# Two decoder layers: recurrent mixer and FFN, then attention and eight experts

A Trainium2 kernel in Tile, and a series of changes to it. Each change is traced through the code, then its result is given.

The kernel keeps the residual of 256 tokens in `xr` and runs a recurrent mixer, a dense FFN, attention and a routed layer of eight experts. In `experts`, `onehot` on the Vector engine writes `oh` and `ohs` for a batch of experts, `gather` multiplies `xr` by `ohs` into `xg`, and `back` transposes `oh` into `oT`. For each of four units, `hidden` streams weights from `W`, `turn` transposes the activations and `down` accumulates into the PSUM tile `dn`; `give_back` then scatters the result through `oT` and adds it to `xa`. Gathers and backs of the next batch and gives of the previous expert are interleaved between units as lists of closures. The scheduler derives the semaphores from tile accesses, and a tile whose tag has no free slot waits until the readers of an earlier tile of that tag are done.

## The kernel

This version passes the check below. Parts that the changes do not touch are left out, as marked.

~~~python
import itertools
import math
from contextlib import ExitStack
import numpy as np
import concourse.bass as bass
import concourse.bacc as bacc
import concourse.tile as tile
from concourse import mybir
from concourse.bass_utils import run_bass_kernel_spmd
F32 = mybir.dt.float32
F32R = mybir.dt.float32r
I32 = mybir.dt.int32
U8 = mybir.dt.uint8
AF = mybir.ActivationFunctionType
ALU = mybir.AluOpType
AX = mybir.AxisListType
PSUM = bass.MemoryType.PSUM
D = 1024
T = 256
NE = 8
FFN = 2816
ED = 3584
LAMBDA_INIT = 0.8 - 0.6 * math.exp(-0.3)
RMS_EPS = 1e-6
GN_EPS = 64e-5
C_DECAY = math.exp(-0.5)
NEG = -1.0e30
CAP = 96
CAPS = (96, 96, 96, 96, 96, 64, 64, 64)
BATCHES = ((0,), (5, 1), (2, 6), (3, 4), (7,))
UNITS = (256, 256, 256, 128)
NR3 = 2
PC = {}
# ... lines 34 to 39 left out
NPC = _n
CF = {"ident": (0, 128), "blk2": (128, 2), "iota8": (130, 8), "freq": (138, 8), "su": (146, 128),
      "ones": (274, 128), "blk": (402, 128), "iota": (530, 128), "caus": (658, 256), "id32": (914, 32)}
NCF = 946
NCF0 = 146
LEVELS = (1, 2, 4, 8, 16)
NCI = 256 + 32 * len(LEVELS)
def _shape_constants():
    p = np.arange(128)[:, None]
    j = np.arange(128)[None, :]
    cf = np.zeros((128, NCF), np.float32)
    def put(name, v):
        a, w = CF[name]
        cf[:, a:a + w] = v
    put("ident", p == j)
    put("su", p < j)
    put("ones", 1.0)
# ... lines 57 to 73 left out
PLAN = "hhhhhhhhhhhhhhhhhhhhhhhhaahhhhhhaahaahhaaahhhhahhhbbbahhabhhhhhhbhaa0hb0h0h0hhhhfbhcbbfhfbfb0fhfcfhfchhhhb0ffffhhchbcb1111hcfcc1fgchhfffchf1hhccgcgg1hdgdf0ddddggfddgdfc2222gg2dd22ddd333ggff333f3ggggooooonoooN"
PLAN2 = "qqqqqqqqqQQQkkkQQqkqkqqQQ0QQQ0QQqQ1QQQQ1QK0v22QqqkKqqqqQk13KvKv2vvvVKK3vv4w45K3vV654VwyyxyozoV75V6vwVxV67VV7xVzozo"
K_ORDER = (0, 2, 1, 3, 4, 6, 5, 7)
NWARM = 8
def body(tc, I, out, stop=None):
    nc = tc.nc
    V, S, G, PE = nc.vector, nc.scalar, nc.gpsimd, nc.tensor
    with ExitStack() as ctx:
        def pool(st, name, bufs, **k):
            return st.enter_context(tc.tile_pool(name=name, bufs=bufs, reuse_waits="tile", **k))
# ... lines 84 to 87 left out
        xr = resid.tile([128, 2, D], F32, name="x")
        for t in range(2):
            nc.sync.dma_start(xr[:, t, :], I["x"][:, t, :])
        cf = consts.tile([128, NCF], F32, name="cf")
        pc = consts.tile([128, NPC], F32, name="pc")
        ci = consts.tile([128, NCI], U8, name="ci")
        nc.sync.dma_start(cf[:, :NCF0], I["cf"][:, :NCF0])
        def C(name):
            a, w = CF[name]
            return cf[:, a:a + w]
        def P(name, i=None):
            a, w = PC[name]
            return pc[:, a:a + w] if i is None else pc[:, a + i:a + i + 1]
        ident = C("ident")
        def split(hi, lo, src, E=V):
            S.activation(hi, src, AF.Copy)
            E.tensor_tensor(lo, src, hi.bitcast(F32), op=ALU.subtract)
        wps = [pool(ctx, "wp", 3)] * 3
        nw = [0]
        def load(src, n=2048):
            pl, tag = raws[nraw[0] % len(raws)]
            raw = pl.tile([128, 2048], F32, name="raw", tag=tag)
            nraw[0] += 1
            nc.sync.dma_start(raw[:, :n], src)
            return raw
        def hi_lo():
            pl = wps[nw[0] % len(wps)]
            nw[0] += 1
            w = pl.tile([128, 2, 1024], F32R, name="w")
            return w[:, 0], w[:, 1]
        def wsplit(raw, i):
            hi, lo = hi_lo()
            split(hi, lo, raw[:, i * 1024:(i + 1) * 1024])
            return hi, lo
        def wtile(src, parts, n=2048):
            raw = load(src, n)
            return [wsplit(raw, i) for i in range(parts)]
        class Stream:
            def __init__(self, srcs):
                self.srcs, self.raws, self.used = iter(srcs), [], 0
            def load_to(self, n):
                while len(self.raws) < n:
                    self.raws.append(load(next(self.srcs)))
            def next(self):
                self.used += 1
                self.load_to(self.used)
                return self.raws[self.used - 1]
        def mm(o, l, r, start=True, stop=True):
            PE.matmul(o, l, r, start=start, stop=stop, skip_group_check=True)
        def mm3(o, lh, rh, start, stop):
            mm(o, lh[0], rh[0], start, False)
            mm(o, lh[0], rh[1], False, False)
            mm(o, lh[1], rh[0], False, stop)
        def mm6(prods, start, stop):
            for n, (o, l, r) in enumerate(prods):
                mm(o, l[0], r[0], start and all(o is not q[0] for q in prods[:n]), False)
                mm(o, l[1], r[0], False, False)
            for n, (o, l, r) in enumerate(prods):
                mm(o, l[0], r[1], False, stop and all(o is not q[0] for q in prods[n + 1:]))
        def rsqrt_steps(pl, x, n, name):
            y = pl.tile([128, n], I32, name=name + "y")
            t = pl.tile([128, n], F32, name=name + "t")
# ... lines 150 to 159 left out
        def result_of(g):
            while True:
                try:
                    next(g)
                except StopIteration as r:
                    return r.value
        def rsqrt(*a):
            return result_of(rsqrt_steps(*a))
        def x_part(hT, ps, tag, h, gain, ks=None):
            for k in (range(4 * h, 4 * h + 4, 2) if ks is None else ks):
                p = ps.tile([128, 2, T], F32, name=tag)
# ... lines 171 to 184 left out
        def sq_part(ss, h, junk):
            for t in range(2):
                S.activation(junk, xr[:, t, h * 512:(h + 1) * 512], AF.Square, accum_out=ss[:, h, t:t + 1])
        def rstd_steps(pl, ss, name):
            V.tensor_tensor(ss[:, 0, :], ss[:, 0, :], ss[:, 1, :], op=ALU.add)
            yield
            V.tensor_scalar(ss[:, 0, :], ss[:, 0, :], 1.0 / D, RMS_EPS, op0=ALU.mult, op1=ALU.add)
            yield
            return (yield from rsqrt_steps(pl, ss[:, 0, :], 2, name))
        def rstd(*a):
            return result_of(rstd_steps(*a))
        def add_half(acc, h):
            w = slice(h * 512, (h + 1) * 512)
            for t in range(2):
                V.tensor_tensor(xr[:, t, w], acc[t], xr[:, t, w], op=ALU.add)
# ... lines 200 to 208 left out
        def tok_mm(*a):
            run(tok_steps(*a))
        def run(g):
            for _ in g:
                pass
        def seq(*gens):
            for g in gens:
                yield from g
        def together(*gens):
            gens = list(gens)
            while gens:
                gens = [g for g in gens if next(g, g) is not g]
        def dump():
            nc.sync.dma_start(out.rearrange("(t p) d -> p t d", p=128), xr)
        hTp = pool(ctx, "hT", 1)
        def new_hT():
            return (hTp.tile([128, 8, T], F32R, name="hThi"), hTp.tile([128, 8, T], F32R, name="hTlo"))
        ssp = pool(ctx, "ssp", 2)
        with ExitStack() as st:
# ... lines 228 to 233 left out
            dp = one.tile([128, 72], F32, name="dp")
            _d = [0]
            def dcol(n):
                a = _d[0]
                _d[0] += n
                return dp[:, a:a + n]
            def affine(name, n, a, b=0.0):
                c = dcol(n)
                V.tensor_scalar(c, P(name), a, b, op0=ALU.mult, op1=ALU.add)
                return c
            start = ExitStack()
            start.enter_context(tc.manual_schedule())
            raw0 = raws[0][0].tile([128, 2048], F32, name="raw")
# ... lines 247 to 251 left out
            with tc.tile_pool(name="m_n", bufs=1) as tp:
                ss = ssp.tile([128, 2, 2], F32, name="ss")
                junk = tp.tile([128, 2, 512], F32, name="junk")
                xn = tp.tile([128, 2, D], F32, name="xn")
# ... lines 256 to 267 left out
                p = psw.tile([128, 128], F32, name="pw")
# ... lines 269 to 281 left out
                pk = [(psc if k % 2 else pse).tile([128, 2, T], F32, name="pc" if k % 2 else "pe") for k in range(4)]
# ... lines 283 to 304 left out
            def load_w(i):
                wq[i] = wtile(I["w_in"][i], 2)
            def proj(i):
# ... lines 308 to 310 left out
                p = psw.tile([128, T], F32, name="pw")
# ... lines 312 to 320 left out
            lora = one.tile([128, 3, 512], F32, name="lora")
            nc.sync.dma_start(lora, I["lora"])
            nc.sync.dma_start(cf[:, NCF0:], I["cf"][:, NCF0:])
            with tc.tile_pool(name="m_ci", bufs=1) as tp:
                ci32 = tp.tile([128, NCI], I32, name="ci32")
# ... lines 326 to 332 left out
            zero = one.tile([128, 128], F32, name="zero")
            V.memset(zero, 0.0)
            def shifted(dst, p, i):
                S.activation(dst, p, AF.Copy, scale=omu[:, i:i + 1])
                V.scalar_tensor_tensor(dst[:, 1:], p[:, :T - 1], P("mu", i), dst[:, 1:],
                                       op0=ALU.mult, op1=ALU.add)
# ... lines 339 to 342 left out
            for i in range(4):
                t_ = ab.tile([128, 2, 2, 2, 2, 128], F32, name=f"AB{i}")
                G.memset(t_, 0.0)
                ABs.append(t_)
                t_ = ab.tile([128, 4, 128], F32, name=f"G{i}")
                G.memset(t_, 0.0)
                Gs.append(t_)
            for i in range(2):
                t_ = ab.tile([128, len(LEVELS), 4, 32], F32, name=f"X{i}")
# ... lines 352 to 354 left out
                t_ = ab.tile([64, 4, 64], F32, name=f"R64{i}")
# ... lines 356 to 371 left out
            wa = one.tile([128, T], F32, name="wa")
            xg = one.tile([128, T], F32, name="xg")
            def low_rank():
                p = [psw.tile([128, T], F32, name="pw") for _ in range(2)]
# ... lines 376 to 391 left out
            gw = one.tile([128, 2, 4, 128], F32, name="gw")
            yT = (one.tile([128, 8, T], F32R, name="yThi"), one.tile([128, 8, T], F32R, name="yTlo"))
            osb = one.tile([128, 2, 8, 64], F32, name="osb")
            mask = ci[:, 0:256][:, None, :].to_broadcast([128, 2, 256])
            st_ = [{} for _ in range(4)]
            def elem(hp):
                d = st_[hp]
                cs = slice(hp * 128, (hp + 1) * 128)
                k0 = wk.tile([128, T], F32, name="k0")
                shifted(k0, (yield from proj(2 + 3 * hp)), 6 + hp)
                r0 = wk.tile([128, T], F32, name="r0")
                shifted(r0, (yield from proj(3 + 3 * hp)), 2 + hp)
                v0 = wk.tile([128, T], F32, name="v0")
                shifted(v0, (yield from proj(4 + 3 * hp)), 10 + hp)
                pd = pse.tile([128, 2, T], F32, name="pe")
                mm(pd[:, 0, :], lora[:, 0, cs], wa)
                mm(pd[:, 1, :], lora[:, 1, cs], wa)
                ta = wk.tile([128, T], F32, name="ta", bufs=1)
                w = wk.tile([128, T], F32, name="tmp")
# ... lines 411 to 414 left out
                Wc = wk.tile([128, 2, 129], F32, name="Wc", bufs=1)
                Wi = wk.tile([128, 2, 128], F32, name="Wi", bufs=1)
                mid = wk.tile([128, 3], F32, name="mid", bufs=4)
# ... lines 418 to 426 left out
                sq = wk.tile([128, T], F32, name="tmp")
                S.activation(sq, k0, AF.Square, scale=P("k_k", hp))
                pn = pse.tile([128, 2, T], F32, name="pe")
# ... lines 430 to 432 left out
                kss = wk.tile([128, 4], F32, name="kss")
                V.tensor_scalar(kss, pn[:, 0, 0:4], 1e-24, None, op0=ALU.max)
                rn = rsqrt(wk, kss, 4, "kn")
                rnb = wk.tile([128, 4, 64], F32, name="rnb", bufs=1)
                S.activation(rnb, rn[:, :, None].to_broadcast([128, 4, 64]), AF.Copy)
                pn = pse.tile([128, 2, T], F32, name="pe")
# ... lines 439 to 441 left out
                kk = wk.tile([128, 2, 128], F32, name="kk", bufs=1)
# ... lines 443 to 445 left out
                ar = wk.tile([128, 2, 2, 128], F32, name="ar", bufs=4)
                V.scalar_tensor_tensor(ar[:, 0], kk, -1.0, Wc[:, :, 0:128], op0=ALU.mult, op1=ALU.mult)
                V.tensor_tensor(ar[:, 1], r0.rearrange("p (a b) -> p a b", a=2), Wc[:, :, 1:], op=ALU.mult)
                bw = wk.tile([128, 2, 128], F32, name="bw")
# ... lines 450 to 452 left out
                tk = wk.tile([128, T], F32, name="tmp")
                S.activation(tk, ta, AF.Identity, scale=kah[:, hp:hp + 1], bias=okah[:, hp:hp + 1])
                V.tensor_tensor(k0, k0, tk, op=ALU.mult)
                kw = wk.tile([128, 2, 128], F32, name="kw")
                V.tensor_tensor(kw, k0.rearrange("p (a b) -> p a b", a=2), Wi, op=ALU.mult)
                yield
                qb = wk.tile([128, T], F32, name="tmp")
                V.scalar_tensor_tensor(qb, r0, P("r_k", hp), k0, op0=ALU.mult, op1=ALU.mult)
                pb = pse.tile([128, 2, T], F32, name="pe")
                mm(pb[:, 0, :], C("blk"), qb)
                b_ = one.tile([128, T], F32, name=f"bon{hp}")
# ... lines 464 to 466 left out
            def ptile(hp):
                return psi[hp % 2].tile([128, 4, 128], F32, name="pi")
            def ctile():
                return psc.tile([128, 4, 128], F32, name="pc")
            def scores(hp):
                d = st_[hp]
                bw, kw, ar, v0 = d["bw"], d["kw"], d["ar"], d["v0"]
                AB = ABs[hp]
# ... lines 475 to 487 left out
                tok = ab.tile([128, 4, 128], F32, name="tok", bufs=4)
# ... lines 489 to 491 left out
            def inverse(hp):
# ... lines 493 to 495 left out
                def blk(i, n=32):
                    return slice(i * n, (i + 1) * n)
                def AT(c, rows, cols):
                    return ABs[hp][rows, 0, c // 2, c % 2, 0, cols]
                def blocks_mm(lhs, rhs):
                    p = ptile(hp)
                    for c in range(4):
                        for i in range(4):
                            mm(p[blk(i), c, 0:32], lhs(c, blk(i)), rhs(c, blk(i)))
                    return p[:, :, 0:32]
                R = None
                for n in range(nl):
                    Xp = blocks_mm(lambda c, b: AT(c, b, b), lambda c, b: id32[b] if n == 0 else R[b, c, :])
                    om = ci[:, 256 + 32 * n:288 + 32 * n][:, None, :].to_broadcast([128, 4, 32])
                    X = Xs[q][:, n]
# ... lines 511 to 514 left out
                    else:
                        Rp = blocks_mm(lambda c, b: Gm[b, c, :], lambda c, b: X[b, c, :])
                        R = wk.tile([128, 4, 32], F32, name=f"R{q}", bufs=1)
                        S.activation(R, Rp, AF.Copy)
                    Gm = wk.tile([128, 4, 32], F32, name=f"Gm{q}", bufs=1)
# ... lines 520 to 529 left out
                X = wk.tile([128, 4, 32], F32, name=f"R{q}", bufs=1)
# ... lines 531 to 546 left out
                X = wk.tile([128, 4, 64], F32, name=f"X64{q}", bufs=1)
# ... lines 548 to 554 left out
            def chain(hp):
                d = st_[hp]
                AB = ABs[hp]
                tok, ar, mid, Gf = d["tok"], d["ar"], d["mid"], Gs[hp]
                Sb = None
                for t in range(2):
# ... lines 561 to 567 left out
                    xs = wk.tile([128, 128], F32, name="xs", bufs=4)
# ... lines 569 to 574 left out
                    sa = wk.tile([128, 128], F32, name="sa", bufs=4)
# ... lines 576 to 578 left out
                    if t == 0:
                        mm(px[:, 2, :], tok[:, 3, :], vt, True, False)
                        mm(px[:, 2, :], tok[:, 2, :], sa, False, True)
                        Sb = wk.tile([128, 128], F32, name="Sb")
# ... lines 583 to 597 left out
            def gnorm(hp):
                o4 = osb[:, :, 2 * hp:2 * hp + 4, :]
                st8 = wk.tile([128, 2, 2, 4], F32, name="gst")
# ... lines 601 to 603 left out
                o2 = wk.tile([128, 2, 4, 64], F32, name="o2", bufs=1)
# ... lines 605 to 611 left out
                pg = pse.tile([128, 2, T], F32, name="pe")
# ... lines 613 to 616 left out
                pu = pse.tile([128, 2, T], F32, name="pe")
                for q in range(2):
                    mm(pu[:, q, :], lora[:, 2, (hp + q) * 128:(hp + q + 1) * 128], xg)
                for q in range(2):
                    hq = hp + q
                    y_ = wk.tile([128, T], F32, name="tmp")
# ... lines 623 to 626 left out
            hv_ = one.tile([128, 4, T], F32, name="hv")
            def lru(j):
                xc = wk.tile([128, T], F32, name="xc", bufs=1)
                tav = wk.tile([128, T], F32, name="tav", bufs=1)
                txv = wk.tile([128, T], F32, name="txv", bufs=1)
                av = wk.tile([128, T], F32, name="av", bufs=1)
# ... lines 633 to 638 left out
                pgt = psw.tile([128, 2, T], F32, name="pw")
# ... lines 640 to 645 left out
                a2 = wk.tile([128, T], F32, name="tmp2")
# ... lines 647 to 654 left out
            def lru_gate(*js):
              for j in js:
                p = yield from proj(18 + j)
                g2 = wk.tile([128, T], F32, name="tmp2")
# ... lines 659 to 667 left out
            ss1 = ssp.tile([128, 2, 2], F32, name="ss")
            def out_half(kh):
                for h in range(2):
                    acc = [psw.tile([128, 512], F32, name="pw") for _ in range(2)]
                    yield from tok_steps(acc, yT, range(4 * kh, 4 * kh + 4), wtile(I["w_out"][2 * h + kh], 2), True, True)
                    add_half(acc, h)
                    if kh == 1:
                        x_part(hT1, pse, "pe", h, "ln1")
                        sq_part(ss1, h, wk.tile([128, 512], F32, name="o2", bufs=1))
            ch = [chain(hp) for hp in range(4)]
            def heads():
                yield from low_rank()
                wt1.append(wsplit(raw1, 1))
                for hp in range(4):
                    yield from elem(hp)
                    yield from scores(hp)
                    if hp == 0:
                        nc.sync.dma_start(gw, I["gates"])
            def tail(g, name):
                yield from g
            def norm_of(hp):
                gnorm(hp)
                yield
# ... lines 691 to 754 left out
        def expert_weights():
            def rows(m, r, u):
                per = 8 if m == "m_gu" else 4
                e = ranks[r]
                for i in range(per * u, per * u + (per if UNITS[u] == 256 else per // 2)):
                    yield I[m][e, i] if isinstance(e, int) else I[m][bass.ds(e, 1), i].rearrange("e p n -> (e p) n")
            last = None
            for r in itertools.chain(*BATCHES):
                for u in range(len(UNITS)):
                    yield from rows("m_gu", r, u)
                    if last:
                        yield from rows("m_down", *last)
                    last = r, u
            yield from rows("m_down", *last)
# ... lines 769 to 772 left out
        def tables():
            rows = tabp.tile([128, 5, 64], F32, name="rows")
            nc.scalar.dma_start(rows, I["rows"].broadcast_to([128, 5, 64]))
            posi = tabp.tile([128, 2], I32, name="posi")
            nc.scalar.dma_start(posi, I["pos"])
            posf = tabp.tile([128, 2], F32, name="posf")
            V.tensor_copy(posf, posi)
            ang = tabp.tile([128, 2, 8], F32, name="ang")
            for t in range(2):
                V.tensor_scalar(ang[:, t, :], C("freq"), posf[:, t:t + 1], None, op0=ALU.mult)
            rk = tabp.tile([128, 2, 8], F32, name="rk")
            MAGIC = 12582912.0
# ... lines 785 to 792 left out
            sn = tabp.tile([128, 2, 8], F32, name="sn")
            cn = tabp.tile([128, 2, 8], F32, name="cn")
# ... lines 795 to 798 left out
            tab = tabp.tile([128, 2, 4, 2, 8], F32, name="tab")
# ... lines 800 to 804 left out
            dots = tabp.tile([128, 2], F32, name="dots")
            for n in range(2):
                jk = tabp.tile([128, 64], F32, name="jk")
# ... lines 808 to 810 left out
            nlam = tabp.tile([128, 1], F32, name="nlam")
            V.tensor_tensor(nlam, dots[:, 1:2], dots[:, 0:1], op=ALU.subtract)
            V.tensor_scalar(nlam, nlam, LAMBDA_INIT, None, op0=ALU.subtract)
            subg = tabp.tile([128, 1], F32, name="subg")
            V.tensor_scalar(subg, P("sub"), 1.0 - LAMBDA_INIT, None, op0=ALU.mult)
            rt = tabp.tile([128, 8, NE], F32, name="rt")
# ... lines 817 to 821 left out
        comb = rout.tile([128, 2, NE], F32, name="comb")
        slot = rout.tile([128, 3, NE], F32, name="slot")
        comb2 = rout.tile([128, 2, NE], F32, name="comb2")
        slot2 = rout.tile([128, 3, NE], F32, name="slot2")
        key = rout.tile([128, NE], F32, name="key")
        key8 = rout.tile([128, NE], F32, name="key8")
        rank = rout.tile([128, NE], mybir.dt.uint32, name="rank")
        perm = rout.tile([128, NE, NE], F32, name="perm")
        pjk = rout.tile([128, 3, NE, NE], F32, name="pjk")
        cmax = rout.tile([128, 2], F32, name="cmax")
        cint = rout.tile([128, 1], I32, name="cint")
        m8 = rout.tile([128, 2, 8], F32, name="m8")
        i8 = rout.tile([128, 2, 8], mybir.dt.uint32, name="i8")
        f8 = rout.tile([128, 2, 8], F32, name="f8")
        o12 = rout.tile([128, 2, 2, NE], F32, name="o12")
        sel = rout.tile([128, 2, NE], F32R, name="sel")
        cr = rout.tile([128, 2, 128], F32R, name="cr")
        ge = rout.tile([128, 2, 2], F32, name="ge")
        with ExitStack() as st:
# ... lines 841 to 846 left out
            pr = pst.tile([128, 2, T], F32, name="pt")
            for t in range(2):
                mm(pr[:, 0, t * 128:(t + 1) * 128], rs[:, t:t + 1].to_broadcast([128, 128]), ident)
            rb = one.tile([128, T], F32, name="rb")
            S.activation(rb, pr[:, 0, :], AF.Copy)
            rb2 = rb[:, None, :].to_broadcast([128, 2, T])
            fT = (one.tile([128, 22, T], F32R, name="fThi"), one.tile([128, 22, T], F32R, name="fTlo"))
            def up(src):
                wt = wtile(src, 2)
                p = ps.tile([128, 2, T], F32, name="pu")
                for a in range(2):
                    hi, lo = wt[a]
                    for k in range(8):
                        w = slice(k * 128, (k + 1) * 128)
                        mm3(p[:, a, :], (hi[:, w], lo[:, w]), (hT[0][:, k, :], hT[1][:, k, :]), k == 0, k == 7)
                return p
            def down(acc, h, c):
                if c < 5:
                    wt = wtile(I["f_down"][h, c], 2)
                else:
                    wt = wtile(I["f_dtail"][h], 1, 1024)
                tok_mm(acc, fT, range(4 * c, min(4 * c + 4, 22)), wt, c == 0, c == 5)
            acc = [psa.tile([128, 512], F32, name=f"acc{t}") for t in range(2)]
            for j in range(11):
                pg = up(I["f_gate"][j])
                pu = up(I["f_up"][j])
                g = wk.tile([128, 2, T], F32, name="g")
                u = wk.tile([128, 2, T], F32, name="u")
# ... lines 875 to 884 left out
            ss2 = ssp.tile([128, 2, 2], F32, name="ss")
            for h in range(2):
                if h == 1:
                    acc = [psa.tile([128, 512], F32, name=f"acc{t}") for t in range(2)]
# ... lines 889 to 892 left out
                sq_part(ss2, h, wk.tile([128, 2, T], F32, name="u").rearrange("p a b -> p (a b)"))
        if stop == "ffn":
            return dump()
        with ExitStack() as st:
# ... lines 897 to 905 left out
            rs2 = ssp.tile([128, 2], F32, name="rs2")
            V.tensor_tensor(rs2, rs, rs, op=ALU.mult)
            V.tensor_scalar(rs2, rs2, 1.0 / 64, None, op0=ALU.mult)
            def qkv(j):
                pq = [psq.tile([128, 512], F32, name="pq") for _ in range(2)]
                for h in range(2):
                    yield from tok_steps(pq, hT, range(4 * h, 4 * h + 4), wtile(I["w_qkv"][2 * j + h], 2), h == 0, h == 1)
                return pq
            oT = (one.tile([128, 8, T], F32R, name="oThi"), one.tile([128, 8, T], F32R, name="oTlo"))
            qT = [one.tile([128, 8, T], F32, name="qT0")]
            qT.append(two.tile([128, 8, T], F32, name="qT1"))
            def late(n):
                return lp.tile([128, 512], F32, name=n)
            vs = two.tile([128, 2, D], F32, name="vs")
            caus = C("caus")
            def qk_in(hh, d):
                d["ss"] = ss = wk.tile([128, 2, 2, 8], F32, name="qss")
                d["qs"] = qs = raw5.tile([128, 2048], F32, name="raw").rearrange(
# ... lines 924 to 932 left out
            def qk_fin(hh, d):
# ... lines 934 to 941 left out
                for t in range(2):
# ... lines 943 to 945 left out
                    m = wk.tile([128, 4, 2, 8, 8], F32, name="rm", bufs=1)
# ... lines 947 to 952 left out
                    for q in range(2):
                        p = pss.tile([128, 4, 128], F32, name="pt")
# ... lines 955 to 960 left out
            def v_in(hh):
                pq = yield from qkv(4 + hh)
                for t in range(2):
                    S.activation(vs[:, t, hh * 512:(hh + 1) * 512], pq[t], AF.Copy, scale=rs[:, t:t + 1])
                    yield
            cols = (slice(0, 128), slice(128, 384))
            aTs = [None] * 8
            def soft(h):
                mx = wk.tile([128, 4], F32, name="mx")
                sm = wk.tile([128, 4], F32, name="sm")
                s = wk.tile([128, 2, 384], F32, name="s")
                ps_ = [pss.tile([128, 384], F32, name="pt") for _ in range(2)]
# ... lines 973 to 997 left out
                pt = ps.tile([128, 4, 128], F32, name="pa")
                for b in range(3):
                    PE.transpose(pt[:, b, :], s[:, 0, b * 128:(b + 1) * 128], ident)
                aTs[h] = aT = wk.tile([128, 3, 128], F32, name="aT", bufs=6)
                S.activation(aT, pt[:, 0:3, :], AF.Copy)
                yield
            def weigh(h0):
                po = pso.tile([128, 2, 2, 128], F32, name="po")
# ... lines 1006 to 1015 left out
                ss = wk.tile([128, 2, 2], F32, name="oss")
# ... lines 1017 to 1022 left out
                p = ps.tile([128, 2, 2, 128], F32, name="pa")
# ... lines 1024 to 1033 left out
            def w_o(h, wt, kh, t, b0=0):
                tt = slice(t * 128, (t + 1) * 128)
                for b, (hi, lo) in enumerate(wt, b0):
                    k = 4 * kh + 2 * b
                    mm6([(acc[h][t], (oT[0][:, k + i, tt], oT[1][:, k + i, tt]),
                          (hi[:, i * 512:(i + 1) * 512], lo[:, i * 512:(i + 1) * 512])) for i in range(2)],
                        k == 0, k == 6)
            def added(h, t):
                w = slice(h * 512, (h + 1) * 512)
                V.tensor_tensor(xr[:, t, w], acc[h][t], xr[:, t, w], op=ALU.add)
            def turned(h, t):
                p = pss.tile([128, 4, 128], F32, name="pt")
                for k in range(4):
                    PE.transpose(p[:, k, :], xr[:, t, h * 512 + k * 128:h * 512 + (k + 1) * 128], ident)
                S.activation(rT[:, 4 * h:4 * h + 4, t * 128:(t + 1) * 128], p, AF.Copy)
            def logits(h, t):
                for k in range(4 * h, 4 * h + 4):
                    mm(pl[t][:, :NE], rT[:, k, t * 128:(t + 1) * 128], rt[:, k, :], k == 0, k == 7)
# ... lines 1052 to 1073 left out
            def squared(h, t):
                w = slice(h * 512, (h + 1) * 512)
                S.activation(late("qsq"), xr[:, t, w], AF.Square, accum_out=ss3[:, h, t:t + 1])
            def warm(n):
                p = ps.tile([128, 512], F32, name="pa")
                for _ in range(n):
                    mm(p, cr[:, 0, :], oT[0][:, 0:2, :])
# ... lines 1081 to 1090 left out
            def first_out():
                for h in range(2):
                    acc[h] = [psq.tile([128, 512], F32, name="pq") for _ in range(2)]
                    wt = wtile(I["w_o"][2 * h], 2)
                    for t in range(2):
                        w_o(h, wt, 0, t)
                        yield
# ... lines 1098 to 1109 left out
            def step2(c):
                if any(count2[x] < length[x] for x in todo2[c][1]):
                    return False
                next(todo2[c][0])
                count2[c] += 1
                used2.append(c)
                return True
# ... lines 1117 to 1136 left out
            rT = one.tile([128, 8, T], F32, name="rT", tag="qT0")
            ss3 = ssp.tile([128, 2, 2], F32, name="ss")
            pp = pso.tile([128, 3, NE], F32, name="po")
# ... lines 1140 to 1145 left out
            W = Stream(expert_weights())
# ... lines 1147 to 1151 left out
            pl[0] = psq.tile([128, 512], F32, name="pq")
# ... lines 1153 to 1161 left out
            pl[1] = psq.tile([128, 512], F32, name="pq")
# ... lines 1163 to 1190 left out
        with ExitStack() as st:
# ... lines 1192 to 1196 left out
            xa = wk.tile([128, 2, D], F32, name="xa", bufs=1)
# ... lines 1198 to 1207 left out
            def read_ranks():
                for r in range(1, NE):
                    ranks[r] = nc.values_load(rank[0:1, r:r + 1].bitcast(I32), engines=[mybir.EngineType.SP],
                                              min_val=0, max_val=NE - 1)
            def ordered(dst, src, n):
                V.tensor_tensor(pjk[:, :n], src[:, :, None, :].to_broadcast([128, n, NE, NE]),
                                perm[:, None, :, :].to_broadcast([128, n, NE, NE]), op=ALU.mult)
                V.tensor_reduce(dst, pjk[:, :n], axis=AX.X, op=ALU.add)
            def onehot(batch, caps, base):
                n = sum(caps)
                oh = wk.tile([128, 2, 2 * CAP], F32, name="oh", bufs=2)
                ohs = wk.tile([128, 2, 2 * CAP], F32, name="ohs", bufs=1)
                for t in range(2):
                    o = 0
                    for r, cap in zip(batch, caps):
                        sl = (slot2 if ranked else slot)[:, t, r:r + 1]
                        iot = C("iota")[:, :cap]
                        if base is not None:
                            V.tensor_scalar(oh[:, t, o:o + cap], iot, float(base + CAPS[r]), sl, op0=ALU.add,
                                            op1=ALU.is_equal)
                        else:
                            V.tensor_scalar(oh[:, t, o:o + cap], iot, sl, None, op0=ALU.is_equal)
                        o += cap
                    V.tensor_scalar(ohs[:, t, :n], oh[:, t, :n], rs3[:, t:t + 1], None, op0=ALU.mult)
                return oh, ohs
            def gather(xg, ohs, k, n):
                p = ps.tile([128, 2, 2 * CAP], F32, name="pt")
                for i in range(2):
                    for t in range(2):
                        mm(p[:, i, :n], xr[:, t, (k + i) * 128:(k + i + 1) * 128], ohs[:, t, :n], t == 0, t == 1)
                S.activation(xg[:, k, :n], p[:, 0, :n], AF.Copy, scale=ln3[:, k:k + 1])
                V.tensor_scalar(xg[:, k + 1, :n], p[:, 1, :n], ln3[:, k + 1:k + 2], None, op0=ALU.mult)
            def back(oT, oh, caps):
                p = ps.tile([128, 2, 2, 128], F32, name="pt")
                o = 0
                for a, cap in enumerate(caps):
                    for t in range(2):
                        PE.transpose(p[:cap, a, t, :], oh[:, t, o:o + cap], ident)
                    S.activation(oT[:cap, a], p[:cap, a], AF.Copy)
                    if cap == 64:
                        V.tensor_copy(oT[64:128, a], p[:64, a])
                    o += cap
            def hidden(W, G, n, xs):
                p = psg.tile([128, 3, 512], F32, name="gu")
                per = 256 // n
                for k in range(8):
                    if k % per == 0:
                        w = W.next()
                    for g in range(G):
                        for c in range(4):
                            o = (k % per * 4 + c) * 2 * n
                            mm(p[32 * c:32 * c + 32, g, :2 * n], xs(k, g), w[:, o:o + 2 * n], k == 0, k == 7)
                sg = wk.tile([128, 3, 256], F32, name="sg", bufs=1)
                S.activation(sg[:, :G, :n], p[:, :G, :n], AF.Silu)
                V.tensor_tensor(sg[:, :G, :n], p[:, :G, n:2 * n], sg[:, :G, :n], op=ALU.mult)
                return sg
            def turn(sg, G, n):
                hT = wk.tile([128, 3, 256], F32, name="hT")
                for g in range(G):
                    V.transpose(hT[:, g, :n], sg[:, g, :n])
                return hT
            DOWN = {3: [(0, 0, 0, 512, 0, 0, 1), (1, 1, 0, 512, 0, 0, 1), (2, 2, 0, 512, 0, 0, 1),
                        (3, 0, 768, 256, 0, 0, 1), (3, 1, 768, 256, 0, 256, 0),
                        (0, 0, 512, 256, 1, 0, 1), (1, 1, 512, 256, 1, 0, 1), (2, 2, 512, 256, 1, 0, 1),
                        (3, 2, 768, 256, 1, 0, 1)],
                    2: [(2 * h + g, g, 512 * h, 512, 0, 0, 1) for h in range(2) for g in range(2)]}
            def down(W, dn, hT, G, n, first, last):
                for i in range(n // 32):
                    if i % 2 == 0:
                        w = W.next()
                    o = i % 2 * 1024
                    for cg, g, a, wd, b, at, fresh in DOWN[G]:
                        mm(dn[32 * cg:32 * cg + 32, b, at:at + wd], hT[:, g, 32 * i:32 * i + 32], w[:, o + a:o + a + wd],
                           first and i == 0 and bool(fresh), last and i == n // 32 - 1)
            def give_back(r, a, dn, G, oT, fresh, done):
                n = 32 * G
                y = wk.tile([128, D], F32, name="y", bufs=1)
                yh = wk.tile([128, D], F32R, name="yh", bufs=1)
                yl = wk.tile([128, D], F32R, name="yl", bufs=1) if G == 3 else None
                S.activation(y[:n, :512], dn[:n, 0, :], AF.Copy)
                if G == 2:
                    V.tensor_copy(y[:n, 512:], dn[64:128, 0, :])
                else:
                    V.tensor_copy(y[:n, 512:768], dn[:n, 1, :256])
                    for g in range(3):
                        src = dn[96:128, g // 2, g % 2 * 256:(g % 2 + 1) * 256]
                        dst = y[32 * g:32 * g + 32, 768:]
                        if g % 2:
                            V.tensor_copy(dst, src)
                        else:
                            S.activation(dst, src, AF.Copy)
                for h in range(2):
                    w = slice(h * 512, (h + 1) * 512)
                    split(yh[:n, w], yh[64:128, w] if G == 2 else yl[:n, w], y[:n, w])
                def give(h, t):
                    w = slice(h * 512, (h + 1) * 512)
                    p = ps.tile([128, 512], F32, name="pt")
                    if G == 2:
                        mm(p, oT[:, a, t, :], yh[:, w])
                    else:
                        for v in (yh, yl):
                            mm(p, oT[:n, a, t, :], v[:n, w], v is yh, v is yl)
                    V.scalar_tensor_tensor(xa[:, t, w], p, comb2[:, t, r:r + 1], (xr if fresh else xa)[:, t, w],
                                           op0=ALU.mult, op1=ALU.add)
                    if done:
                        nc.sync.dma_start(out[t * 128:(t + 1) * 128, w], xa[:, t, w])
                return [lambda h=h, t=t: give(h, t) for h in range(2) for t in range(2)]
            def experts(base, W, first=None, second=None):
                def caps_of(batch):
                    return [CAPS[r] if base is None else CAP for r in batch]
                def new_batch(b):
                    caps = caps_of(BATCHES[b])
                    oh, ohs = onehot(BATCHES[b], caps, base)
                    xg = wk.tile([128, 8, 2 * CAP], F32, name="xg")
                    oT = wk.tile([128, 2, 2, 128], F32R, name="ohT", bufs=3)
                    return xg, oT, [lambda k=k: gather(xg, ohs, k, sum(caps)) for k in range(0, 8, 2)] + \
                        [lambda: back(oT, oh, caps)]
                xg, oT, todo = new_batch(0)
                for f in todo[:4]:
                    f()
                later, todo = todo[4:], []
                if first:
                    first()
                last = None
                for b, batch in enumerate(BATCHES):
                    for a, r in enumerate(batch):
                        caps = caps_of(batch)
                        G, at = caps[a] // 32, sum(caps[:a])
                        more = []
                        if a == len(batch) - 1 and b < len(BATCHES) - 1:
                            nxg, noT, more = new_batch(b + 1)
                            more, later = more[:2] + later + more[2:], []
                        def xs(k, g):
                            return xg[:, k, at + 32 * g:at + 32 * g + 32]
                        for u, n in enumerate(UNITS):
                            sg = hidden(W, G, n, xs)
                            if last:
                                lr, la, lG, lu, lhT, ldn, loT = last
                                down(W, ldn, lhT, lG, UNITS[lu], lu == 0, lu == len(UNITS) - 1)
                                if lu == len(UNITS) - 1:
                                    todo += give_back(lr, la, ldn, lG, loT, lr == 0 and base is None, False)
                            if u == 0:
                                dn = psd.tile([128, 2, 512], F32, name="dn")
                            last = r, a, G, u, turn(sg, G, n), dn, oT
                            if second:
                                second()
                                second = None
                            if u in (0, 3):
                                for f in more[:3 if u == 0 else None]:
                                    f()
                                more = more[3:]
                            else:
                                for f in todo[:2]:
                                    f()
                                todo = todo[2:]
                    if b < len(BATCHES) - 1:
                        xg, oT = nxg, noT
                lr, la, lG, lu, lhT, ldn, loT = last
                down(W, ldn, lhT, lG, UNITS[lu], lu == 0, True)
                for f in give_back(lr, la, ldn, lG, loT, False, True):
                    f()
            def token_weights():
# ... lines 1370 to 1376 left out
                ordered(comb2, comb, 2)
                for i, (r0, r1) in enumerate(((0, 5), (5, NE))):
                    V.tensor_reduce(cmax[:, i:i + 1], slot2[:, 2, r0:r1], axis=AX.X, op=ALU.max)
                V.tensor_scalar(cmax[:, 1:2], cmax[:, 1:2], float(CAPS[0] - CAPS[7]), None, op0=ALU.add)
                V.tensor_tensor(cmax[:, 0:1], cmax[:, 0:1], cmax[:, 1:2], op=ALU.max)
                V.tensor_copy(cint, cmax[:, 0:1])
            ranked = False
            def first():
                nonlocal ranked
                ranking()
                ranked = True
                W.load_to(len(raws))
                token_weights()
            experts(None, W, first, read_ranks)
            ms.close()
            cnt = nc.values_load(cint[0:1, 0:1], min_val=0, max_val=T + CAP)
            with tc.If(cnt > CAP):
                for over in (0, CAP):
                    experts(over, Stream(expert_weights()))
def _pack(inputs):
    f = {k: np.asarray(v) for k, v in inputs.items()}
    cf, ci = _shape_constants()
    A = {"cf": cf, "ci": ci}
    def cols(v):
        return v.reshape(-1, 128).T
    def blocks(w, nk, width):
        R, Cc = w.shape[-2:]
        lead = w.shape[:-2]
        n = len(lead)
        w = w.reshape(lead + (R // (128 * nk), nk, 128, Cc // width, width))
        w = w.transpose(tuple(range(n)) + (n + 3, n, n + 2, n + 1, n + 4))
        return np.ascontiguousarray(w).reshape(lead + (Cc // width * (R // (128 * nk)), 128, nk * width))
    def pairs(w):
        Cc = w.shape[1]
        w = w.reshape(8, 128, Cc // 256, 2, 128).transpose(2, 1, 3, 0, 4)
        return np.ascontiguousarray(w).reshape(Cc // 256, 128, 2048)
    A["x"] = np.ascontiguousarray(f["x"][0].reshape(2, 128, D).transpose(1, 0, 2))
    A["pos"] = np.ascontiguousarray(f["positions"][0].reshape(2, 128).T)
    w = f["e_w_in"][0]
    tiles = [w[:, 2560:2688], w[:, 2688:2816]]
    for hp in range(4):
        for o in (1536, 1024, 2048):
            tiles.append(w[:, o + hp * 128:o + (hp + 1) * 128])
    tiles.append(w[:, :1024])
    A["w_in"] = pairs(np.concatenate(tiles, axis=1))
    A["w_out"] = blocks(f["e_w_out"][0], 4, 512)
    A["f_gate"] = pairs(f["e_ffn_gate"][0])
    A["f_up"] = pairs(f["e_ffn_up"][0])
    w = f["e_ffn_down"][0]
    A["f_down"] = blocks(w[:2560], 4, 512).reshape(2, 5, 128, 2048)
    A["f_dtail"] = blocks(w[2560:], 2, 512)
    A["w_qkv"] = blocks(f["o_w_qkv"][0], 4, 512)
    A["w_o"] = blocks(f["o_w_o"][0], 4, 512)
    gu = []
    for a, n in ((0, 256), (1024, 256), (2048, 256), (3072, 128)):
        w = np.stack([f[k][0][..., a:a + 4 * n].reshape(NE, 8, 128, 4, n) for k in ("o_moe_gate", "o_moe_up")], axis=4)
        gu.append(w.reshape(NE, 8, 128, 8 * n) if n == 256 else
                  w.reshape(NE, 4, 2, 128, 1024).transpose(0, 1, 3, 2, 4).reshape(NE, 4, 128, 2048))
    A["m_gu"] = np.ascontiguousarray(np.concatenate(gu, axis=1))
    w = f["o_moe_down"][0]
    parts = []
    for a, n in ((0, 256), (1024, 256), (2048, 256), (3072, 128)):
        v = w[:, a:a + 4 * n].reshape(NE, 4, n // 32, 32, D).transpose(0, 2, 1, 3, 4)
        parts.append(v.reshape(NE, n // 64, 2, 128, D).transpose(0, 1, 3, 2, 4).reshape(NE, n // 64, 128, 2 * D))
    A["m_down"] = np.ascontiguousarray(np.concatenate(parts, axis=1))
    A["router"] = np.ascontiguousarray(f["o_router"][0].reshape(8, 128, NE).transpose(1, 0, 2))
    pcv = np.zeros((128, NPC), np.float32)
    def put(name, v):
        a, n = PC[name]
        pcv[:, a:a + n] = v.reshape(128, n)
    put("ln0", cols(f["e_ln_mix"][0]))
    put("ln1", cols(f["e_ln_ffn"][0]))
    put("ln2", cols(f["o_ln_mix"][0]))
    put("ln3", cols(f["o_ln_ffn"][0]))
    mu = f["e_shift_mu"][0]
    put("mu", cols(np.concatenate([mu[1536:1792], mu[:1536]])))
    for n, k in (("w0", "e_w0"), ("a0", "e_a0"), ("k_k", "e_k_k"), ("k_a", "e_k_a"), ("r_k", "e_r_k"),
                 ("gn_w", "e_gn_w"), ("gn_b", "e_gn_b"), ("cw", "e_conv_w"), ("cb", "e_conv_b"),
                 ("ba", "e_gate_a_b"), ("bx", "e_gate_x_b"), ("lam", "e_lru_lambda"), ("sub", "o_subln")):
        put(n, cols(f[k][0].reshape(-1)))
    for n, k in (("qg", "o_q_norm"), ("kg", "o_k_norm")):
        g = np.ones(64, np.float32)
        g[16:] = f[k][0][16:]
        put(n, np.concatenate([g, g]))
    A["pc"] = pcv
    lora = np.zeros((128, 3, 512), np.float32)
    lora[0:64, 0] = f["e_w2"][0]
    lora[64:128, 1] = f["e_a2"][0]
# ... lines 1465 to 1479 left out
def kernel(**inputs):
    A = _pack(inputs)
    nc = bacc.Bacc("TRN2", target_bir_lowering=False, num_devices=1)
    I = {k: nc.dram_tensor(k, v.shape, mybir.dt.from_np(v.dtype), kind="ExternalInput").ap() for k, v in A.items()}
    o = nc.dram_tensor("out_0_dram", (T, D), F32, kind="ExternalOutput").ap()
    with tile.TileContext(nc) as tc:
        body(tc, I, o)
    r = run_bass_kernel_spmd(nc, [A], core_ids=[0])
    return r.results[0]["out_0_dram"].reshape(1, T, D)
~~~

## The check

Each version is built for the chip and then run in the instruction-level simulator with its race detector on. The run must end, and the outputs must be finite and agree with the reference within bounds. A version can fail by a data race (a PSUM bank conflict among them), a semaphore race, a deadlock, NaN or inf, wrong values, a read of memory that it has not written, or a refusal by the build. The simulator fills memory that was never written with NaN and refuses most reads of bytes that still belong to an earlier tile. Tile gives a tile its slot at its first write; tiles of one tag take their slots in the order in which the code first writes them, while other ready work may be reordered; a deadlock over slots is found when the kernel is built.

## Change 1, to the kernel above

~~~diff
--- before.py
+++ after.py
@@ -1215,7 +1215,7 @@
                 V.tensor_reduce(dst, pjk[:, :n], axis=AX.X, op=ALU.add)
             def onehot(batch, caps, base):
                 n = sum(caps)
-                oh = wk.tile([128, 2, 2 * CAP], F32, name="oh", bufs=2)
+                oh = wk.tile([128, 2, 2 * CAP], F32, name="oh", bufs=1)
                 ohs = wk.tile([128, 2, 2 * CAP], F32, name="ohs", bufs=1)
                 for t in range(2):
                     o = 0
@@ -1244,8 +1244,6 @@
                     for t in range(2):
                         PE.transpose(p[:cap, a, t, :], oh[:, t, o:o + cap], ident)
                     S.activation(oT[:cap, a], p[:cap, a], AF.Copy)
-                    if cap == 64:
-                        V.tensor_copy(oT[64:128, a], p[:64, a])
                     o += cap
             def hidden(W, G, n, xs):
                 p = psg.tile([128, 3, 512], F32, name="gu")
@@ -1262,28 +1260,36 @@
                 V.tensor_tensor(sg[:, :G, :n], p[:, :G, n:2 * n], sg[:, :G, :n], op=ALU.mult)
                 return sg
             def turn(sg, G, n):
-                hT = wk.tile([128, 3, 256], F32, name="hT")
-                for g in range(G):
-                    V.transpose(hT[:, g, :n], sg[:, g, :n])
-                return hT
+                nq = n // 128
+                hT = wk.tile([128, 6, 128], F32, name="hT")
+                todo_ = [(g, q) for g in range(G) for q in range(nq)]
+                for b in range(0, len(todo_), 4):
+                    part = todo_[b:b + 4]
+                    p = ps.tile([128, 4, 128], F32, name="pt")
+                    for i, (g, q) in enumerate(part):
+                        PE.transpose(p[:, i, :], sg[:, g, q * 128:(q + 1) * 128], ident)
+                    S.activation(hT[:, b:b + len(part), :], p[:, :len(part), :], AF.Copy)
+                return hT[:, :G * nq].rearrange("p (g q) (c s) -> p g q c s", q=nq, c=4)
             DOWN = {3: [(0, 0, 0, 512, 0, 0, 1), (1, 1, 0, 512, 0, 0, 1), (2, 2, 0, 512, 0, 0, 1),
                         (3, 0, 768, 256, 0, 0, 1), (3, 1, 768, 256, 0, 256, 0),
                         (0, 0, 512, 256, 1, 0, 1), (1, 1, 512, 256, 1, 0, 1), (2, 2, 512, 256, 1, 0, 1),
                         (3, 2, 768, 256, 1, 0, 1)],
                     2: [(2 * h + g, g, 512 * h, 512, 0, 0, 1) for h in range(2) for g in range(2)]}
             def down(W, dn, hT, G, n, first, last):
-                for i in range(n // 32):
+                nq = n // 128
+                for i in range(4 * nq):
+                    c, q = divmod(i, nq)
                     if i % 2 == 0:
                         w = W.next()
                     o = i % 2 * 1024
                     for cg, g, a, wd, b, at, fresh in DOWN[G]:
-                        mm(dn[32 * cg:32 * cg + 32, b, at:at + wd], hT[:, g, 32 * i:32 * i + 32], w[:, o + a:o + a + wd],
-                           first and i == 0 and bool(fresh), last and i == n // 32 - 1)
+                        mm(dn[32 * cg:32 * cg + 32, b, at:at + wd], hT[:, g, q, c, :], w[:, o + a:o + a + wd],
+                           first and i == 0 and bool(fresh), last and i == 4 * nq - 1)
             def give_back(r, a, dn, G, oT, fresh, done):
                 n = 32 * G
                 y = wk.tile([128, D], F32, name="y", bufs=1)
                 yh = wk.tile([128, D], F32R, name="yh", bufs=1)
-                yl = wk.tile([128, D], F32R, name="yl", bufs=1) if G == 3 else None
+                yl = wk.tile([128, D], F32R, name="yl", bufs=1)
                 S.activation(y[:n, :512], dn[:n, 0, :], AF.Copy)
                 if G == 2:
                     V.tensor_copy(y[:n, 512:], dn[64:128, 0, :])
@@ -1298,15 +1304,12 @@
                             S.activation(dst, src, AF.Copy)
                 for h in range(2):
                     w = slice(h * 512, (h + 1) * 512)
-                    split(yh[:n, w], yh[64:128, w] if G == 2 else yl[:n, w], y[:n, w])
+                    split(yh[:n, w], yl[:n, w], y[:n, w])
                 def give(h, t):
                     w = slice(h * 512, (h + 1) * 512)
                     p = ps.tile([128, 512], F32, name="pt")
-                    if G == 2:
-                        mm(p, oT[:, a, t, :], yh[:, w])
-                    else:
-                        for v in (yh, yl):
-                            mm(p, oT[:n, a, t, :], v[:n, w], v is yh, v is yl)
+                    for v in (yh, yl):
+                        mm(p, oT[:n, a, t, :], v[:n, w], v is yh, v is yl)
                     V.scalar_tensor_tensor(xa[:, t, w], p, comb2[:, t, r:r + 1], (xr if fresh else xa)[:, t, w],
                                            op0=ALU.mult, op1=ALU.add)
                     if done:
@@ -1390,8 +1393,8 @@
             experts(None, W, first, read_ranks)
             ms.close()
             cnt = nc.values_load(cint[0:1, 0:1], min_val=0, max_val=T + CAP)
-            with tc.If(cnt > CAP):
-                for over in (0, CAP):
+            for over in (0, CAP):
+                with tc.If(cnt > CAP + over):
                     experts(over, Stream(expert_weights()))
 def _pack(inputs):
     f = {k: np.asarray(v) for k, v in inputs.items()}
@@ -1433,12 +1436,7 @@
         gu.append(w.reshape(NE, 8, 128, 8 * n) if n == 256 else
                   w.reshape(NE, 4, 2, 128, 1024).transpose(0, 1, 3, 2, 4).reshape(NE, 4, 128, 2048))
     A["m_gu"] = np.ascontiguousarray(np.concatenate(gu, axis=1))
-    w = f["o_moe_down"][0]
-    parts = []
-    for a, n in ((0, 256), (1024, 256), (2048, 256), (3072, 128)):
-        v = w[:, a:a + 4 * n].reshape(NE, 4, n // 32, 32, D).transpose(0, 2, 1, 3, 4)
-        parts.append(v.reshape(NE, n // 64, 2, 128, D).transpose(0, 1, 3, 2, 4).reshape(NE, n // 64, 128, 2 * D))
-    A["m_down"] = np.ascontiguousarray(np.concatenate(parts, axis=1))
+    A["m_down"] = blocks(f["o_moe_down"][0], 2, 1024)
     A["router"] = np.ascontiguousarray(f["o_router"][0].reshape(8, 128, NE).transpose(1, 0, 2))
     pcv = np.zeros((128, NPC), np.float32)
     def put(name, v):
~~~

This change gives `oh` one buffer, turns the hidden activations with PE transposes, repacks `m_down`, sends two-group experts through `yl`, and gates each overflow pass separately. Two things are to be checked: whether every `back` that reads `oh` comes before the next `onehot` needs its slot, and whether the chunk order of `hT[:, g, q, c, :]` matches the row order of `m_down`.

The tag `oh` has one slot. `new_batch(0)` fills it, `for f in todo[:4]:` runs the four gathers, and `later, todo = todo[4:], []` keeps batch 0's `back`. `BATCHES[0]` is `(0,)`, so the first trip calls `new_batch(b + 1)` at once, and its `onehot` writes a second `oh`. That write needs the slot, which is free only after the transposes of batch 0's `back`.

`more = more[:2] + later + more[2:]` puts that `back` third, behind two gathers of batch 1, and the three first write their `pt` tiles in that order. The gathers read `ohs`, which `V.tensor_scalar(ohs[:, t, :n], oh[:, t, :n], rs3[:, t:t + 1], None, op0=ALU.mult)` makes from the second `oh`. So the second `oh` waits for `back`, `back` for the gathers' `pt` tiles, and the gathers for the second `oh`.

In `hT`, chunk (c, q) holds rows c·n + 128·q of the unit, which is 128·i, and `blocks(f["o_moe_down"][0], 2, 1024)` packs consecutive 128-row blocks in pairs, so that place agrees. The circle over the one slot remains, and the kernel cannot be scheduled.

Verdict: it deadlocks.

Result: the version deadlocked.

~~~text
DeadlockException: Deadlock detected!
Tile oh_5960 (needed by I-5962, InstTensorScalarPtr from kernel.py::1229) is waiting for a slot of tag 'oh' (without tag= or offset=, a tile's tag is its name) of pool 'e_wk' (bufs=1); all of that tag's slots are held by oh_5890.
Tile raw_6430 (needed by I-6431, InstDMACopy from kernel.py::111) is waiting for a slot of tag 'raw' (without tag= or offset=, a tile's tag is its name) of pool 'raw2' (bufs=5); all of that tag's slots are held by raw_5715, raw_6328, raw_6360, raw_6374, raw_6388.
If the tiles on a line above must be live at the same time, raise bufs= for their tag or give some of them another tag.
  line 1483, in kernel: with tile.TileContext(nc) as tc:
~~~

## Change 2, to the kernel above

~~~diff
--- before.py
+++ after.py
@@ -29,7 +29,7 @@
 CAPS = (96, 96, 96, 96, 96, 64, 64, 64)
 BATCHES = ((0,), (5, 1), (2, 6), (3, 4), (7,))
 UNITS = (256, 256, 256, 128)
-NR3 = 2
+NR3 = 3
 PC = {}
 _n = 0
 for _name, _w in (("ln0", 8), ("ln1", 8), ("ln2", 8), ("ln3", 8), ("mu", 14), ("w0", 4), ("a0", 4), ("k_k", 4),
@@ -1266,39 +1266,48 @@
                 for g in range(G):
                     V.transpose(hT[:, g, :n], sg[:, g, :n])
                 return hT
-            DOWN = {3: [(0, 0, 0, 512, 0, 0, 1), (1, 1, 0, 512, 0, 0, 1), (2, 2, 0, 512, 0, 0, 1),
-                        (3, 0, 768, 256, 0, 0, 1), (3, 1, 768, 256, 0, 256, 0),
-                        (0, 0, 512, 256, 1, 0, 1), (1, 1, 512, 256, 1, 0, 1), (2, 2, 512, 256, 1, 0, 1),
-                        (3, 2, 768, 256, 1, 0, 1)],
-                    2: [(2 * h + g, g, 512 * h, 512, 0, 0, 1) for h in range(2) for g in range(2)]}
+            DOWN = {3: ([(g, g, 0, 512, 0, 0, 1) for g in range(3)],
+                        [(3, 0, 768, 256, 0, 0, 1), (3, 1, 768, 256, 0, 256, 0)] +
+                        [(g, g, 512, 256, 1, 0, 1) for g in range(3)] + [(3, 2, 768, 256, 1, 0, 1)]),
+                    2: tuple([(2 * c + g, g, 512 * h + 256 * c, 256, 0, 256 * h, 1 - h)
+                              for c in range(2) for g in range(2)] for h in range(2))}
             def down(W, dn, hT, G, n, first, last):
-                for i in range(n // 32):
-                    if i % 2 == 0:
+                def products(i, w, o, ps_):
+                    for cg, g, a, wd, b, at, fresh in ps_:
+                        a = o + (a if not last else a % 512)
+                        mm(dn[32 * cg:32 * cg + 32, b, at:at + wd], hT[:, g, 32 * i:32 * i + 32], w[:, a:a + wd],
+                           first and i == 0 and bool(fresh), last and i == n // 32 - 1)
+                if last and G == 2:
+                    for h in range(2):
                         w = W.next()
-                    o = i % 2 * 1024
-                    for cg, g, a, wd, b, at, fresh in DOWN[G]:
-                        mm(dn[32 * cg:32 * cg + 32, b, at:at + wd], hT[:, g, 32 * i:32 * i + 32], w[:, o + a:o + a + wd],
-                           first and i == 0 and bool(fresh), last and i == n // 32 - 1)
+                        for i in range(n // 32):
+                            products(i, w, i * 512, DOWN[G][h])
+                elif last:
+                    w = [W.next(), W.next()]
+                    for i in range(n // 32):
+                        for h in range(2):
+                            products(i, w[h], i * 512, DOWN[G][h])
+                else:
+                    for i in range(n // 32):
+                        if i % 2 == 0:
+                            w = W.next()
+                        products(i, w, i % 2 * 1024, DOWN[G][0] + DOWN[G][1])
             def give_back(r, a, dn, G, oT, fresh, done):
                 n = 32 * G
-                y = wk.tile([128, D], F32, name="y", bufs=1)
                 yh = wk.tile([128, D], F32R, name="yh", bufs=1)
-                yl = wk.tile([128, D], F32R, name="yl", bufs=1) if G == 3 else None
-                S.activation(y[:n, :512], dn[:n, 0, :], AF.Copy)
-                if G == 2:
-                    V.tensor_copy(y[:n, 512:], dn[64:128, 0, :])
-                else:
-                    V.tensor_copy(y[:n, 512:768], dn[:n, 1, :256])
-                    for g in range(3):
-                        src = dn[96:128, g // 2, g % 2 * 256:(g % 2 + 1) * 256]
-                        dst = y[32 * g:32 * g + 32, 768:]
-                        if g % 2:
-                            V.tensor_copy(dst, src)
-                        else:
-                            S.activation(dst, src, AF.Copy)
+                yl = yh[64:] if G == 2 else wk.tile([128, D], F32R, name="yl", bufs=1)
                 for h in range(2):
-                    w = slice(h * 512, (h + 1) * 512)
-                    split(yh[:n, w], yh[64:128, w] if G == 2 else yl[:n, w], y[:n, w])
+                    if G == 2:
+                        parts = [(0, 64, 512 * h + 256 * c, 256, dn[64 * c:64 * c + 64, 0, 256 * h:256 * h + 256])
+                                 for c in range(2)]
+                    elif h == 0:
+                        parts = [(0, 96, 0, 512, dn[:96, 0, :])]
+                    else:
+                        parts = [(0, 96, 512, 256, dn[:96, 1, :256])] + \
+                            [(32 * g, 32, 768, 256, dn[96:128, g // 2, g % 2 * 256:(g % 2 + 1) * 256]) for g in range(3)]
+                    for p0, np_, c0, wd, src in parts:
+                        cs = slice(c0, c0 + wd)
+                        split(yh[p0:p0 + np_, cs], yl[p0:p0 + np_, cs], src)
                 def give(h, t):
                     w = slice(h * 512, (h + 1) * 512)
                     p = ps.tile([128, 512], F32, name="pt")
@@ -1349,7 +1358,7 @@
                             if u == 0:
                                 dn = psd.tile([128, 2, 512], F32, name="dn")
                             last = r, a, G, u, turn(sg, G, n), dn, oT
-                            if second:
+                            if second and u == 1:
                                 second()
                                 second = None
                             if u in (0, 3):
~~~

This change raises `NR3`, regroups `DOWN` by column half, reads the last unit's weights as one tile per half, splits `dn` without `y`, and calls `second` one unit later. Two things are to be checked: whether the start flags in `DOWN` preserve partial sums sharing a bank and quadrant of `dn`, and whether the last unit's `m_down` tiles hold the columns at which `products` reads them.

`dn` is [128, 2, 512] in F32, so each `b` is one bank and each `cg` one quadrant. By the Trainium skill's page on PSUM, a starting matmul clears the written bits of its whole bank and quadrant, and a later one without start overwrites where the bit is clear. Starts occur only in unit 0, where both lists are joined. With three groups, `(3, 0, 768, 256, 0, 0, 1)` starts and `(3, 1, 768, 256, 0, 256, 0)` does not; with two, `1 - h` starts columns 0–255 only. Each bank and quadrant in use has one start, issued first, so the partial sums survive.

The last unit has n = 128: four chunks i in two tiles. `products` reads tile h at 512·i for chunk i, columns from 512·h. `_pack` still uses `v.reshape(NE, n // 64, 2, 128, D).transpose(0, 1, 3, 2, 4)`, which puts chunks 2h and 2h + 1 in tile h, 1024 columns each. Offset 512·i there is chunk 2h + i // 2, column half i % 2.

For h = 0, i = 1, chunk 1's activations meet chunk 0's columns 512–1023. Of eight pairs (h, i) only (0, 0) and (1, 3) match, so every expert adds wrong sums to `xa`.

Verdict: it gives wrong values.

Result: the version gave wrong values.

~~~text
output 0 (1, 256, 1024): relative error 3.672e-01 (under 2e-2 is asked for); farthest at (0, 156, 767): 11.384378433227539 for -12.136417388916016
~~~

## Change 3, to the kernel above

~~~diff
--- before.py
+++ after.py
@@ -1244,8 +1244,6 @@
                     for t in range(2):
                         PE.transpose(p[:cap, a, t, :], oh[:, t, o:o + cap], ident)
                     S.activation(oT[:cap, a], p[:cap, a], AF.Copy)
-                    if cap == 64:
-                        V.tensor_copy(oT[64:128, a], p[:64, a])
                     o += cap
             def hidden(W, G, n, xs):
                 p = psg.tile([128, 3, 512], F32, name="gu")
@@ -1262,28 +1260,36 @@
                 V.tensor_tensor(sg[:, :G, :n], p[:, :G, n:2 * n], sg[:, :G, :n], op=ALU.mult)
                 return sg
             def turn(sg, G, n):
-                hT = wk.tile([128, 3, 256], F32, name="hT")
-                for g in range(G):
-                    V.transpose(hT[:, g, :n], sg[:, g, :n])
-                return hT
+                nq = n // 128
+                hT = wk.tile([128, 6, 128], F32, name="hT")
+                todo_ = [(g, q) for g in range(G) for q in range(nq)]
+                for b in range(0, len(todo_), 4):
+                    part = todo_[b:b + 4]
+                    p = ps.tile([128, 4, 128], F32, name="pt")
+                    for i, (g, q) in enumerate(part):
+                        PE.transpose(p[:, i, :], sg[:, g, q * 128:(q + 1) * 128], ident)
+                    S.activation(hT[:, b:b + len(part), :], p[:, :len(part), :], AF.Copy)
+                return hT[:, :G * nq].rearrange("p (g q) (c s) -> p g q c s", q=nq, c=4)
             DOWN = {3: [(0, 0, 0, 512, 0, 0, 1), (1, 1, 0, 512, 0, 0, 1), (2, 2, 0, 512, 0, 0, 1),
                         (3, 0, 768, 256, 0, 0, 1), (3, 1, 768, 256, 0, 256, 0),
                         (0, 0, 512, 256, 1, 0, 1), (1, 1, 512, 256, 1, 0, 1), (2, 2, 512, 256, 1, 0, 1),
                         (3, 2, 768, 256, 1, 0, 1)],
                     2: [(2 * h + g, g, 512 * h, 512, 0, 0, 1) for h in range(2) for g in range(2)]}
             def down(W, dn, hT, G, n, first, last):
-                for i in range(n // 32):
+                nq = n // 128
+                for i in range(4 * nq):
+                    c, q = divmod(i, nq)
                     if i % 2 == 0:
                         w = W.next()
                     o = i % 2 * 1024
                     for cg, g, a, wd, b, at, fresh in DOWN[G]:
-                        mm(dn[32 * cg:32 * cg + 32, b, at:at + wd], hT[:, g, 32 * i:32 * i + 32], w[:, o + a:o + a + wd],
-                           first and i == 0 and bool(fresh), last and i == n // 32 - 1)
+                        mm(dn[32 * cg:32 * cg + 32, b, at:at + wd], hT[:, g, q, c, :], w[:, o + a:o + a + wd],
+                           first and i == 0 and bool(fresh), last and i == 4 * nq - 1)
             def give_back(r, a, dn, G, oT, fresh, done):
                 n = 32 * G
                 y = wk.tile([128, D], F32, name="y", bufs=1)
                 yh = wk.tile([128, D], F32R, name="yh", bufs=1)
-                yl = wk.tile([128, D], F32R, name="yl", bufs=1) if G == 3 else None
+                yl = wk.tile([128, D], F32R, name="yl", bufs=1)
                 S.activation(y[:n, :512], dn[:n, 0, :], AF.Copy)
                 if G == 2:
                     V.tensor_copy(y[:n, 512:], dn[64:128, 0, :])
@@ -1298,15 +1304,12 @@
                             S.activation(dst, src, AF.Copy)
                 for h in range(2):
                     w = slice(h * 512, (h + 1) * 512)
-                    split(yh[:n, w], yh[64:128, w] if G == 2 else yl[:n, w], y[:n, w])
+                    split(yh[:n, w], yl[:n, w], y[:n, w])
                 def give(h, t):
                     w = slice(h * 512, (h + 1) * 512)
                     p = ps.tile([128, 512], F32, name="pt")
-                    if G == 2:
-                        mm(p, oT[:, a, t, :], yh[:, w])
-                    else:
-                        for v in (yh, yl):
-                            mm(p, oT[:n, a, t, :], v[:n, w], v is yh, v is yl)
+                    for v in (yh, yl):
+                        mm(p, oT[:n, a, t, :], v[:n, w], v is yh, v is yl)
                     V.scalar_tensor_tensor(xa[:, t, w], p, comb2[:, t, r:r + 1], (xr if fresh else xa)[:, t, w],
                                            op0=ALU.mult, op1=ALU.add)
                     if done:
@@ -1390,8 +1393,8 @@
             experts(None, W, first, read_ranks)
             ms.close()
             cnt = nc.values_load(cint[0:1, 0:1], min_val=0, max_val=T + CAP)
-            with tc.If(cnt > CAP):
-                for over in (0, CAP):
+            for over in (0, CAP):
+                with tc.If(cnt > CAP + over):
                     experts(over, Stream(expert_weights()))
 def _pack(inputs):
     f = {k: np.asarray(v) for k, v in inputs.items()}
@@ -1433,12 +1436,7 @@
         gu.append(w.reshape(NE, 8, 128, 8 * n) if n == 256 else
                   w.reshape(NE, 4, 2, 128, 1024).transpose(0, 1, 3, 2, 4).reshape(NE, 4, 128, 2048))
     A["m_gu"] = np.ascontiguousarray(np.concatenate(gu, axis=1))
-    w = f["o_moe_down"][0]
-    parts = []
-    for a, n in ((0, 256), (1024, 256), (2048, 256), (3072, 128)):
-        v = w[:, a:a + 4 * n].reshape(NE, 4, n // 32, 32, D).transpose(0, 2, 1, 3, 4)
-        parts.append(v.reshape(NE, n // 64, 2, 128, D).transpose(0, 1, 3, 2, 4).reshape(NE, n // 64, 128, 2 * D))
-    A["m_down"] = np.ascontiguousarray(np.concatenate(parts, axis=1))
+    A["m_down"] = blocks(f["o_moe_down"][0], 2, 1024)
     A["router"] = np.ascontiguousarray(f["o_router"][0].reshape(8, 128, NE).transpose(1, 0, 2))
     pcv = np.zeros((128, NPC), np.float32)
     def put(name, v):
~~~

This change turns the hidden activations with full PE transposes, repacks `m_down` in 128-row blocks, sends two-group experts through `yl`, and puts each overflow pass under its own `tc.If`. Two things are to be checked: whether chunk `(c, q)` of `hT` meets the matching rows of `m_down` in `down`, and whether `cnt > CAP + over` runs every pass that some expert's token count needs.

`hidden` puts chunk c on partitions 32c to 32c + 31, so row 32c + s, column j of `sg` is token s, feature c·n + j of the unit. After `PE.transpose`, partition j of `hT[:, g, q, c, :]` is feature c·n + 128·q + j. As n is 128·nq, `c, q = divmod(i, nq)` makes this 128·i + j. Tile b of `blocks(f["o_moe_down"][0], 2, 1024)` holds row 256b + p at offset 0 and row 256b + 128 + p at offset 1024. `down` takes a tile every second `i` with `o = i % 2 * 1024`, and units begin at rows 0, 1024, 2048, 3072, which are tiles 0, 4, 8, 12. The same rows meet.

The main pass covers slots below `CAPS[r]`, and each overflow pass the next 96. `cmax` is the larger of the counts of ranks 0–4 and the counts of ranks 5–7 plus 32. So `cnt > 96` means a count above 96 or above 64, and `cnt > 192` a count above 192 or above 160, exactly where each pass's slots begin. They end at 288 and 256, enough for 256 tokens.

Verdict: it passes the check.

Result: the version passed the check.

## Change 4, on top of change 3

~~~diff
--- before.py
+++ after.py
@@ -1393,8 +1393,8 @@
             experts(None, W, first, read_ranks)
             ms.close()
             cnt = nc.values_load(cint[0:1, 0:1], min_val=0, max_val=T + CAP)
-            for over in (0, CAP):
-                with tc.If(cnt > CAP + over):
+            with tc.If(cnt > CAP):
+                for over in (0, CAP):
                     experts(over, Stream(expert_weights()))
 def _pack(inputs):
     f = {k: np.asarray(v) for k, v in inputs.items()}
~~~

This change puts both overflow passes back under a single `tc.If(cnt > CAP)` in place of one conditional per pass. Two things are to be checked: whether the tiles of both passes, such as `oh`, `ohT` and `pt`, can all get their slots when scheduled as one block, and whether the second pass leaves `xa` and `out` right when no expert has tokens left for it.

Each `experts` call makes five `oh` tiles on two slots. In the first trip batch 1's `onehot` runs before batch 0's `back`, so two are live; both are read by `u` 3 of that trip. Every later `back` runs at `u` 3 of the trip that made its `oh`, so the first pass ends with all of them read. `ohT` has three slots. Its fourth tile, which needs the first one's slot, is written at `u` 3 of rank 6, after rank 0's gives ran at `u` 1 and 2 of rank 5. The last gives run at the end of the call, before the second pass begins. A `pt` tile is written and read within one call of `gather`, `back`, `turn` or `give`. No first write stands ahead, in code, of a read it must wait for.

In the second pass `base` is 96. With no tokens left, `ALU.is_equal` yields zeros, so `ohs`, `xg`, both products in `hidden` and `dn` are zero. `base` is not None, so `fresh` is false and `give` adds zero to `xa`. The second store to `out` follows the `V.scalar_tensor_tensor` that rewrites its slice of `xa`, which waits for the first store reading that slice. It writes the same values.

Verdict: it passes the check.

Result: the version passed the check.

## Change 5, on top of change 3

~~~diff
--- before.py
+++ after.py
@@ -1215,7 +1215,7 @@
                 V.tensor_reduce(dst, pjk[:, :n], axis=AX.X, op=ALU.add)
             def onehot(batch, caps, base):
                 n = sum(caps)
-                oh = wk.tile([128, 2, 2 * CAP], F32, name="oh", bufs=2)
+                oh = wk.tile([128, 2, 2 * CAP], F32, name="oh", bufs=1)
                 ohs = wk.tile([128, 2, 2 * CAP], F32, name="ohs", bufs=1)
                 for t in range(2):
                     o = 0
@@ -1326,9 +1326,9 @@
                     return xg, oT, [lambda k=k: gather(xg, ohs, k, sum(caps)) for k in range(0, 8, 2)] + \
                         [lambda: back(oT, oh, caps)]
                 xg, oT, todo = new_batch(0)
-                for f in todo[:4]:
+                for f in todo:
                     f()
-                later, todo = todo[4:], []
+                todo = []
                 if first:
                     first()
                 last = None
@@ -1339,7 +1339,6 @@
                         more = []
                         if a == len(batch) - 1 and b < len(BATCHES) - 1:
                             nxg, noT, more = new_batch(b + 1)
-                            more, later = more[:2] + later + more[2:], []
                         def xs(k, g):
                             return xg[:, k, at + 32 * g:at + 32 * g + 32]
                         for u, n in enumerate(UNITS):
@@ -1356,9 +1355,9 @@
                                 second()
                                 second = None
                             if u in (0, 3):
-                                for f in more[:3 if u == 0 else None]:
+                                for f in more[:2 if u == 0 else None]:
                                     f()
-                                more = more[3:]
+                                more = more[2:]
                             else:
                                 for f in todo[:2]:
                                     f()
~~~

This change gives `oh` one buffer, runs the first batch's `back` at once, and runs two gathers of each later batch at unit 0 and the rest with its `back` at the last unit. Two things are to be checked: whether each `back` has read `oh` before the next `onehot` first writes its slot, and whether the slices of `more` at units 0 and 3 run every gather and `back` before `xg` and `oT` are used.

`for f in todo:` now runs four gathers and `back` for batch 0 before the loop, so both transposes per expert have been issued when the first trip calls `new_batch(b + 1)`. Each later `oh` is made at the last expert of a batch, and its `back` runs at `u` 3 of that same trip. The next `onehot` stands in a later trip. On the one slot, every `oh` therefore waits only for the `ohs` products of the earlier `oh`, which come earlier in code, and for its transposes, whose `pt` tiles come earlier in code too, and the gathers ahead of those read an `ohs` made from the earlier `oh`. No wait points forward.

`more` holds five closures: gathers for `k` 0, 2, 4, 6 and then `back`. At `u` 0, `more[:2 if u == 0 else None]` runs two, and `more = more[2:]` leaves three. At `u` 3 the slice is `more[:None]`, which runs the other two gathers and `back`. All eight rows of the new `xg` are then written. `xg, oT = nxg, noT` follows after the unit loop, so the next batch's `hidden` and the later `give` calls read complete tiles.

Verdict: it passes the check.

Result: the version passed the check.
